# A change to a kernel

A Trainium2 kernel in raw Bass. Each change is traced through the code before it is run; then its result is given, and at the end why.

## The inputs

From the reference program:

~~~python
D_MODEL = 2048
BATCH = 1
SEQ = 256
DEPTH = 1
MIX_WIDTH = D_MODEL
DIFF_WIDTH = MIX_WIDTH // 2
MLA_WIDTH = MIX_WIDTH - DIFF_WIDTH
DIFF_HEAD_DIM = 64
DIFF_V_DIM = 2 * DIFF_HEAD_DIM
DIFF_HEADS = DIFF_WIDTH // DIFF_V_DIM
DIFF_ROT_DIM = DIFF_HEAD_DIM // 4
ROPE_THETA = 500000.0
LAMBDA_INIT_STD = 0.1
MLA_V_DIM = 128
MLA_HEADS = MLA_WIDTH // MLA_V_DIM
MLA_NOPE_DIM = 128
MLA_ROPE_DIM = 64
MLA_ROPE_THETA = 10000.0
Q_LORA_RANK = D_MODEL // 4
KV_LORA_RANK = D_MODEL // 8
D_FF = 4 * D_MODEL
Q_BLOCK = 128
NORM_EPS = 1e-6
N_MOD = 6
DIFF_Q_COLS = DIFF_HEADS * 2 * DIFF_HEAD_DIM
DIFF_K_COLS = DIFF_HEADS * 2 * DIFF_HEAD_DIM
DIFF_V_COLS = DIFF_HEADS * DIFF_V_DIM
IN_COLS = DIFF_Q_COLS + DIFF_K_COLS + DIFF_V_COLS + Q_LORA_RANK + KV_LORA_RANK + MLA_ROPE_DIM
HEAD_DIM = 128
MOBA_HEADS = 8
MOBA_BLOCK = 256
MOBA_TOPK = 3
DSA_HEADS = 8
IDX_HEADS = 16
IDX_DIM = 64
DSA_TOPK_MAX = 256
D_FF_2 = 4 * D_MODEL
ROPE_THETA_2 = 10000.0
Q_CHUNK = 32
RMS_EPS = 1e-6
def setup_inputs(seed=0):
    out = dict(first_inputs(seed))
    for name, value in second_inputs(seed + 1).items():
        if name != "x":
            out[name + "_2"] = value
    return out
def setup_inputs(seed=0):
    import zlib
    import numpy as np
    out = dict(_drawn_inputs(seed))
    spreads = {}
    factors = {'g_norm_mix': 5.476,
     'lambda_q1': 3.966,
     'lambda_k1': 5.527,
     'lambda_q2': 8.0,
     'lambda_k2': 8.0,
     'g_diff_sub': 4.765,
     'g_q_a': 8.0,
     'g_kv_a': 6.742,
     'g_norm_ffn': 2.827,
     'g_pre_mix_2': 2.905,
     'g_post_mix_2': 16.339,
     'g_pre_ffn_2': 49.662,
     'g_post_ffn_2': 89.151}
    for name, (base, spread) in spreads.items():
        noise = np.random.default_rng([zlib.crc32(name.encode()), seed]).standard_normal(out[name].shape)
        drawn = base * np.exp(spread * noise) if base else spread * noise
        out[name] = __import__('jax').numpy.asarray(drawn.astype(out[name].dtype))
    for name, factor in factors.items():
        out[name] = (out[name] * factor).astype(out[name].dtype)
    return out
~~~

## The kernel

This version passes the check below. Parts that the changes do not touch are left out, as marked.

~~~python
from contextlib import ExitStack
import numpy as np
import concourse.bass as bass
from concourse import mybir
ALU = mybir.AluOpType
ACT = mybir.ActivationFunctionType
AX = mybir.AxisListType
F32 = mybir.dt.float32
F32R = mybir.dt.float32r
I32 = mybir.dt.int32
P = 128
D = 2048
S = 256
QT = S // P
KT = D // P
# ... lines 16 to 19 left out
Q_RANK, KV_RANK = D // 4, D // 8
FF = 4 * D
QUARTERS = FF // D
# ... lines 23 to 31 left out
NC = 512
CHUNK = CK * NC
FULL, HALF = KT // CK, KT // CK // 2
# ... lines 35 to 37 left out
ADA = 2
OPEN = 4
BLOCKS = 4
PAIRS, LEAD = 3, 3
# ... lines 42 to 48 stand in the diff
              ("qb", 4, 4 * (Q_RANK // P // CK)), ("kvb", 4, 4), ("out1", 8, 4 * FULL), ("ff1", 8 * QUARTERS, 8 * FULL * QUARTERS),
              ("qk2a", 4, 4 * FULL), ("v2a", 2, 2 * FULL), ("qi2", 2, 2 * FULL), ("ki2", 1, FULL),
              ("qk2b", 4, 4 * FULL), ("v2b", 2, 2 * FULL), ("gates", 8, 8 * FULL), ("moba", 4, 4 * HALF), ("dsa", 4, 4 * HALF), ("o2", 4, 4 * FULL),
              ("ff2", 8 * QUARTERS, 8 * FULL * QUARTERS)]
    first, chunk, group = {}, 0, 0
    for name, groups, chunks in phases:
        first[name] = (chunk, group)
# ... lines 56 to 58 left out
def constants():
    def turn(dim, half, width=P):
        m = np.zeros((P, P), np.float32)
        for j in range(P):
            r = j % dim
            if r < half:
                m[j + half, j] = -1.0
            elif r < 2 * half:
                m[j - half, j] = 1.0
# ... lines 68 to 106 left out
def build(nc, A, out, at):
    first = plan()
# ... lines 109 to 112 left out
    w_ada = [flat("w_ada"), flat("w_ada_2")]
# ... lines 114 to 117 left out
    with ctx:
        def sb(name, shape, dt=F32):
            return ctx.enter_context(nc.sbuf_tensor(name, shape, dt))
        def sem(name):
            return ctx.enter_context(nc.semaphore(name))
# ... lines 123 to 132 left out
        mods = sb("mods", [P, 2 * N_MOD * KT])
        silu = sb("silu", [P, 3 * KT])
# ... lines 135 to 141 left out
        work = sb("work", [P, 7, 4 * S])
        with nc.sbuf_tensor("proj", [P, 56, S], F32) as proj:
# ... lines 144 to 146 left out
        ps = ctx.enter_context(nc.psum_tensor("ps", [P, 8, 512], F32))
# ... lines 148 to 150 left out
        ident, ones = const("ident"), const("ones")
# ... lines 152 to 161 left out
        silu_wide = work[:, 2, 0:32 * KT].rearrange("p (k n) -> p k n", n=32)
        mod_rows = work[:, 2, NC:2 * NC]
        block_rows = [work[:, 3, 0:NC], mod_rows]
        diff_pT = work[:, 5, :].rearrange("p (k j n) -> p k j n", k=QT, j=2)
        pair_tiles = [[ada_ring[0][:, :], ada_ring[1][:, :]], [work[:, 0, :], work[:, 1, :]],
# ... lines 167 to 189 left out
        start_ring += pair_tiles[0:2]
# ... lines 191 to 198 left out
        gain_diagonal = [work[:, 1, u * NC:(u + 1) * NC].rearrange("p (j n) -> p j n", n=P) for u in range(2)]
        token_squares = work[:, 6, 64:64 + 4 * QT].rearrange("p (t q) -> p t q", t=QT)
        x2_tok = work[:, 2:6, :].rearrange("p (t a) n -> p t (a n)", t=QT)
# ... lines 202 to 207 left out
        ada_landed = [[sem(f"ada_landed{e}{i}") for i in range(ADA)] for e in range(2)]
        gate_landed = [sem(f"gate_landed{i}") for i in range(3)]
        late_landed = [[sem(f"late_landed{e}{i}") for i in range(ADA)] for e in range(2)]
        hi_ready, lo_ready, weights_used = sem("hi_ready"), sem("lo_ready"), sem("weights_used")
        group_out = sem("group_out")
        squared, ff_hi, gate_exp, gate_plus, gated = (sem(n) for n in ("squared", "ff_hi", "gate_exp", "gate_plus", "gated"))
        tile_done, tile_out, tile_squared = (sem(n) for n in ("tile_done", "tile_out", "tile_squared"))
        first_copied, ff_summed, down_half = (sem(n) for n in ("first_copied", "ff_summed", "down_half"))
        ada_used, acc_cleared, seg_reduced, mod_ready = (sem(n) for n in ("ada_used", "acc_cleared", "seg_reduced", "mod_ready"))
        wide_ready, rows_summed, rows_copied = sem("wide_ready"), sem("rows_summed"), sem("rows_copied")
# ... lines 218 to 224 stand in the diff
                      + [proj[:, 8 + 4 * k:12 + 4 * k, :].rearrange("p t n -> p (t n)") for k in range(4)])
        scale_landed = [sem(f"scale_landed{i}") for i in range(6)]
        pair_landed = [sem(f"pair_landed{i}") for i in range(PAIRS)]
# ... lines 228 to 242 left out
        turned, rope_step, roped, scored, masked, row_max, neg_max, exp_done, inv_sum, second_scaled, probs_ready = (
            sem(n) for n in ("turned", "rope_step", "roped", "scored", "masked", "row_max", "neg_max", "exp_done",
                             "inv_sum", "second_scaled", "probs_ready"))
        p_turned, pT_ready, pv_done, o_stored = (sem(n) for n in ("p_turned", "pT_ready", "pv_done", "o_stored"))
        dn_sq, dn_sum, dn_diagonal, dn_spread, dn_normed, dn_hi = (
            sem(n) for n in ("dn_sq", "dn_sum", "dn_diagonal", "dn_spread", "dn_normed", "dn_hi"))
# ... lines 249 to 262 left out
        for b in range(2, BLOCKS):
            tile_after.update({TILES * b + m: PER_BLOCK * (b - 1) + c for m, c in enumerate((-1, 0, 0, 1, 1, 2, 3, 3))})
        turn_after = {6: 1}
        turn_after.update({PER_BLOCK * (b - 1) + 4: b for b in range(2, BLOCKS)})
        tiles_issued = {0: (8,), 1: (9,), 2: (10,), 3: (11, 12), 4: (13,), 7: (14,), 8: (15,)}
# ... lines 268 to 275 stand in the diff
        half_tiles = [proj[:, a:a + 4, :].rearrange("p t n -> p (t n)") for a in (24, 28, 32, 48)]
        half_landed = [sem(f"half_landed{i}") for i in range(RING)]
        half_used = sem("half_used")
# ... lines 279 to 285 left out
        def landed(n):
            return 16 * sum(PARTS.get(m, 1) for m in range(n % RAW, n + 1, RAW))
# ... lines 288 to 311 left out
            b = 4 * ((g - first[base][1]) % 2)
            return ps[:, b:b + 4, :]
        OUT1 = [(4 * h + q, q, HALF * h + c) for h in range(2) for q in range(4) for c in range(HALF)]
# ... lines 315 to 320 stand in the diff
        BATCHES = QT * IDX_HEADS // 4
        def index_batches(g):
            return {} if not 1 <= g <= BATCHES // 2 else {1: 2 * g - 2, 6: 2 * g - 1}
# ... lines 324 to 328 left out
        for name, tiles in NORMS:
            adds0[name] = count
            count += {"mix": 3}.get(name, 0)
# ... lines 332 to 351 left out
        def _(sp):
            sp.dma_start(xtok(), A["x"][0].rearrange("(t p) d -> p t d", p=P)).then_inc(x_landed, 16)
            def block_tile(u):
                b, m = u // TILES, u % TILES
                if u >= START:
                    sp.wait_ge(ada_used, ADA * (u - START + 1))
                for t in range(2):
# ... lines 359 to 364 stand in the diff
                for dst, src in parts:
                    sp.dma_start(dst, src).then_inc(raw_landed[n % RAW], 16)
                if n - LEAD in pair_after:
                    ada_pair(pair_after[n - LEAD])
                for h in halves_after.get(n - SPLIT, ()):
                    ada_half(h)
            def ada_half(h):
                k, u, half = h // ADA, h % ADA, D // ADA
                if h == RING - 1:
                    sp.wait_ge(acts_ready, split_done["mix"])
                elif h < RING:
                    sp.wait_ge(ada_used, ADA * 2 * KT)
                else:
                    sp.wait_ge(half_used, h - RING + 1)
                sp.dma_start(half_tiles[h % RING], w_ada[0][k * P:(k + 1) * P, 3 * D + u * half:3 * D + (u + 1) * half])\
                    .then_inc(half_landed[h % RING], 16)
            def ada_pair(p):
                if p < PAIRS - 1:
# ... lines 383 to 390 stand in the diff
            def scale_half(m):
                k, u, half = m // 2, m % 2, D // ADA
                if m < 2:
                    sp.wait_ge(ada_used, ADA * 4 * KT)
                elif m < 4:
                    sp.wait_ge(scored, 8)
                elif m < 6:
                    sp.wait_ge(pv_done, 4)
                else:
                    sp.wait_ge(ada_used, ADA * 4 * KT + m - 5)
                sp.dma_start(scale_tiles[m % 6], w_ada[0][k * P:(k + 1) * P, 4 * D + u * half:4 * D + (u + 1) * half])\
# ... lines 402 to 409 left out
            def loop(phase, w, col, pairs, per=FULL):
                n0 = first[phase][0]
                with sp.Fori(0, pairs) as i:
# ... lines 413 to 420 left out
            for n in range(STARTED):
                start_chunk(n)
                if n == 3:
                    sp.dma_start(consts[:, EARLY:], A["consts"][:, EARLY:]).then_inc(tables_landed, 16)
                for u in tiles_issued.get(n, ()):
# ... lines 426 to 444 left out
                chunk(n, 0, (slot(n), tiled["w_kv_b"][:, :, c * NC:(c + 1) * NC]))
            for p, (g, q, c) in enumerate(OUT1):
                n = first["out1"][0] + p
# ... lines 448 to 453 stand in the diff
                    with sp.Fori(0, 2) as i:
                        groups(n0, q * (8 * FULL) + i * (2 * FULL), w1, q * D + i * (2 * NC), FULL)
                    with sp.Fori(0, 2) as i:
# ... lines 457 to 473 left out
            for q in range(4):
                sp.wait_ge(y_copied, QT * (q + 1))
                sp.dma_start(out[0][:, q * NC:(q + 1) * NC].rearrange("(t p) n -> p t n", p=P), y_tok[:, :, q * NC:(q + 1) * NC])\
                    .then_inc(out_stored, 16)
            sp.wait_ge(out_stored, 16 * 4)
# ... lines 479 to 489 left out
        def _(pool):
# ... lines 491 to 497 left out
            half = D // ADA
            def ada_tile(ring, landed, used, w, seg, row):
                for u in range(ADA):
                    pool.wait_ge(ada_used, used + u + 1)
                    pool.dma_start(ring[u][:, :], w[row, seg * D + u * half:seg * D + (u + 1) * half]).then_inc(landed[u], 16)
# ... lines 503 to 507 left out
            def gate_segment(s):
                w, seg = w_ada[s // N_MOD], s % N_MOD
                for m in range(ADA * KT):
# ... lines 511 to 513 left out
                    pool.wait_ge(ada_used, ADA * (KT * s - 2) + u + 1 if m < 3 else ADA * KT * s + m - 2)
# ... lines 515 to 521 left out
            def output_segment(s):
                w, seg, n0 = w_ada[s // N_MOD], s % N_MOD, KT * s
                for k in range(KT):
                    if k == 1:
                        pool.wait_ge(pv_done, STEP0 + STEPS)
# ... lines 527 to 539 left out
            for k, inv in enumerate(("inv_m", "inv_d")):
                link(nc.gpsimd.tensor_scalar(ang[0], pos, const(inv), None, ALU.mult))
                for s, lead in enumerate((0.25, 0.0)):
                    a = tables[:, 2 * k + s, :]
                    link(nc.gpsimd.tensor_scalar(ang[1], ang[0], 1 / TWO_PI, lead, ALU.mult, ALU.add))
                    link(nc.gpsimd.tensor_scalar(ang[1], ang[1], MAGIC, None, ALU.add))
                    link(nc.gpsimd.tensor_scalar(ang[1], ang[1], -MAGIC, None, ALU.add))
                    src = ang[0]
                    for c in (c1, c2, c3):
                        link(nc.gpsimd.tensor_scalar(ang[2], ang[1], -c, None, ALU.mult))
                        link(nc.gpsimd.tensor_tensor(a, src, ang[2], ALU.add))
                        src = a
                    link(nc.gpsimd.tensor_scalar(a, a, lead * TWO_PI, EDGE, ALU.add, ALU.min))
                    step[0] += 1
                    nc.gpsimd.tensor_scalar(a, a, -EDGE, None, ALU.max).then_inc(pool_step, 1)
                    pool.wait_ge(pool_step, step[0])
            nc.gpsimd.memset(ang[2], 0.0).then_inc(angle_ready, 1)
# ... lines 557 to 563 stand in the diff
                if s == 11:
                    pool.wait_ge(x_updated, 8)
                    nc.gpsimd.memset(y[:, :, :], 0.0).then_inc(y_cleared, 1)
                    pool.wait_ge(seg_reduced, 9)
                    nc.gpsimd.memset(ada_acc(0), 0.0).then_inc(acc_cleared, 1)
# ... lines 569 to 572 left out
                elif s == 8:
                    gate_segment(s)
                elif s == 10:
# ... lines 576 to 579 left out
        def _(act):
            def split_chunk(n, d=0):
# ... lines 582 to 587 left out
                nc.scalar.activation(hi[n % SPLIT][:, 0:k], raw[n % RAW][:, 0:k], ACT.Copy).then_inc(hi_ready, 1)
            def group(n, g, per=FULL, d=0, dg=0, kind="plain", up=0, dup=0, tile=None, batches={}, after={}):
# ... lines 590 to 595 left out
                if kind == "up":
# ... lines 597 to 599 left out
                    nc.scalar.activation(halves(cross[:, :, :]), natural(wide_banks(g)[:, :, 0:S]), ACT.Copy).then_inc(first_copied, 1)
                    act.wait_ge(squared, up + 1 + dup)
                    nc.scalar.activation(f_acts[:, tile, 0:S], cross[:, :, :], ACT.Copy).then_inc(ff_hi, 1)
# ... lines 603 to 633 left out
            def copy_stats(name):
                act.wait_ge(stat_read, stat0[name] + 4)
                nc.scalar.activation(stat_rows, ps[:, 4, 0:S], ACT.Copy).then_inc(stat_copied, 1)
# ... lines 637 to 655 left out
            def norm_split(name, tile0=0, shift=None, tmp=norm_tmp):
                for q, (a, b) in enumerate(pieces_of(name)):
                    act.wait_ge(normed, split0[name] + q + 1)
                    if shift is None:
                        nc.scalar.activation(acts[:, tile0 + a:tile0 + b, 0:S], tmp[:, a:b, :], ACT.Copy).then_inc(n_hi, 1)
# ... lines 661 to 672 left out
            nc.scalar.activation(silu[:, 0:2 * KT], vecs[:, c0:c0 + 2 * KT], ACT.Exp, scale=-1.0).then_inc(silu_exp, 1)
            for t in range(QT):
                for q in range(4):
                    act.wait_ge(x_turned, 4 * t + q + 1)
                    nc.scalar.activation(xT[:, 4 * q:4 * q + 4, t * P:(t + 1) * P],
                                         ps[:, 4 * t + q, :].rearrange("p (j n) -> p j n", n=P), ACT.Copy).then_inc(x_ready, 1)
# ... lines 679 to 682 left out
            def copy_rows(seg):
                act.wait_ge(ada_used, ADA * KT * (seg + 1))
                act.wait_ge(turned_block, BLOCKS) if seg == 2 else act.wait_ge(seg_reduced, seg - 2)
                nc.scalar.activation(mod_rows, ps[:, 6, :], ACT.Copy).then_inc(rows_copied, 1)
            def copy_block(i):
                act.wait_ge(ada_used, ADA * TILES * (i + 1))
                if i >= 2:
                    act.wait_ge(turned_block, i - 1)
                nc.scalar.activation(block_rows[i % 2], ps[:, 6 + i % 2, :], ACT.Copy).then_inc(rows_block, 1)
# ... lines 692 to 725 left out
            def diff_pT_copy(i, t):
                act.wait_ge(p_turned, 2 * i + t + 1)
                nc.scalar.activation(diff_pT[:, :, :, t * P:(t + 1) * P],
                                     ps[:, (7, 4)[t], :].rearrange("p (k j n) -> p k j n", k=QT, j=2), ACT.Copy).then_inc(pT_ready, 1)
            def diff_store(i):
                act.wait_ge(pv_done, i + 1)
# ... lines 732 to 741 left out
            def copy_sums(*segs):
                for seg in segs:
                    act.wait_ge(rows_summed, SUMMED[seg])
                    nc.scalar.activation(SUM_ROWS[seg], ps[:, SUM_BANK[seg], :], ACT.Copy).then_inc(rows_copied, 1)
# ... lines 746 to 759 left out
            def head_squares():
                act.wait_ge(o_stored, 4)
                for h in range(2):
                    nc.scalar.activation(work[:, h, :], proj[:, DQ + 4 * h:DQ + 4 * h + 4, :], ACT.Square).then_inc(dn_sq, 1)
            def head_hi():
                for h in range(2):
                    act.wait_ge(dn_normed, h + 1)
                    nc.scalar.activation(acts[:, 4 * h:4 * h + 4, 0:S], work[:, 4 + h, :].rearrange("p (j n) -> p j n", n=S), ACT.Copy).then_inc(dn_hi, 1)
# ... lines 768 to 773 left out
            def keys_values(c):
# ... lines 775 to 778 left out
                nc.scalar.activation(vtok(VM)[:, :, c * S:(c + 1) * S], left[:, 2:4, :], ACT.Copy).then_inc(group_out, 1)
# ... lines 780 to 795 left out
            def mla_hi(i):
                act.wait_ge(pv_done, KINDS["mla"][0] + i + 1)
                nc.scalar.activation(acts[:, 8 + 4 * i:12 + 4 * i, 0:S], mla_out(i), ACT.Copy).then_inc(o_hi, 1)
# ... lines 799 to 805 left out
            def step_pT_copy(i, t):
                act.wait_ge(p_turned, 2 * (STEP0 + i) + t + 1)
                nc.scalar.activation(pT[:, 0:t + 1, :, t * P:(t + 1) * P],
                                     step_banks(i, t)[:, 0:t + 1, :].rearrange("p k (j n) -> p k j n", n=P), ACT.Copy).then_inc(pT_ready, 1)
            def step_store(i):
                act.wait_ge(pv_done, STEP0 + i + 1)
                nc.scalar.activation(proj[:, QUERY[i]:QUERY[i] + 4, :], step_out(i), ACT.Copy).then_inc(o_stored, 1)
# ... lines 813 to 815 left out
            def heads_hi(i):
                act.wait_ge(weights_used, first["moba"][0] - FULL + 2 * i + 2)
                act.wait_ge(o_stored, 4 + i + 1)
                nc.scalar.activation(acts[:, 4 * i:4 * i + 4, 0:S], proj[:, QUERY[i]:QUERY[i] + 4, :], ACT.Copy).then_inc(o_hi, 1)
            def gated_hi(q):
# ... lines 821 to 823 left out
                nc.scalar.activation(acts[:, 4 * q:4 * q + 4, 0:S], proj[:, GATE[q]:GATE[q] + 4, :], ACT.Copy).then_inc(o_hi, 1)
            def output_square(q):
                act.wait_ge(group_out, first["out1"][1] + OUT1[out1_done[q]][0] + 1)
# ... lines 827 to 831 left out
            hooks.update({out1_done[q] + 1: lambda q=q: output_square(q) for q in range(3)})
            hooks[18] = warm_root
            hooks[27] = lambda: copy_sums(4)
            for p in range(len(OUT1)):
                split_chunk(first["out1"][0] + p + SPLIT)
                if p in hooks:
                    hooks[p]()
# ... lines 839 to 845 stand in the diff
                def up_groups(n, g, k, dn, dg, dk):
                    with act.Fori(0, 2) as i:
                        for u in range(2):
# ... lines 849 to 904 left out
            def copy_x2(q):
                for t in range(QT):
                    act.wait_ge(x2_turned, QT * q + t + 1)
                    nc.scalar.activation(x2_tok[:, t, q * NC:(q + 1) * NC], ps[:, X2_BANKS[q][t], :], ACT.Copy).then_inc(x2_copied, 1)
# ... lines 909 to 935 left out
        def _(dve):
# ... lines 937 to 949 left out
            def ada(u, n, place, d=0, dcol=None, pairs=0):
# ... lines 951 to 967 left out
                dve.wait_ge(ada_used, ADA * (n - 1) + u + 1 + d * ADA)
                V.scalar_tensor_tensor(part, tile[:, :].unsqueeze(1), col, part, ALU.mult, ALU.add).then_inc(ada_used, 1)
# ... lines 970 to 974 left out
            def finish_row(seg):
                dve.wait_ge(seg_reduced, seg - 1)
                b = VEC["b_ada"] + seg * KT
                V.tensor_tensor(mods[:, seg * KT:(seg + 1) * KT].rearrange("p (j c) -> p j c", c=4),
                                ps[:, TURN_BANK.get(seg, 7), :].rearrange("p (c j n) -> p n j c", c=4, j=4)[:, 0],
                                vecs[:, b:b + KT].rearrange("p (j c) -> p j c", c=4), ALU.add).then_inc(mod_ready, 1)
# ... lines 981 to 1030 left out
            def up(tile, k, dk):
                def run(left):
                    dve.wait_ge(first_copied, k + 1 + dk)
                    V.tensor_tensor(halves(cross[:, :, :]), halves(cross[:, :, :]), natural(left[:, :, S:2 * S]), ALU.add).then_inc(ff_summed, 1)
# ... lines 1035 to 1040 left out
            def down_wide(tile, k, dk):
                def run(left):
                    V.tensor_tensor(halves(y[:, tile, :]), halves(y[:, tile, :]), natural(left[:, :, 0:S]), ALU.add).then_inc(down_half, 1)
                    dve.wait_ge(down_half, k + 1 + dk)
                    V.tensor_tensor(halves(y[:, tile, :]), halves(y[:, tile, :]), natural(left[:, :, S:2 * S]), ALU.add).then_inc(group_out, 1)
                return run
            def down_tokens(part):
                def run(left):
                    V.tensor_tensor(halves(y_tok[:, :, part]), halves(y_tok[:, :, part]), natural(left), ALU.add).then_inc(group_out, 1)
                return run
            def gates(tile, k):
                def run(left):
                    dve.wait_ge(gate_exp, k + 1)
                    V.tensor_scalar(cross[:, :, :], cross[:, :, :], 1.0, None, ALU.add).then_inc(gate_plus, 1)
# ... lines 1055 to 1061 left out
            def add_gated(tile, other, k):
                def run(left):
# ... lines 1064 to 1066 left out
                    V.tensor_tensor(proj[:, tile, :], proj[:, tile, :], cross[:, :, :], ALU.add).then_inc(group_out, 1)
# ... lines 1068 to 1070 left out
            def add_squares(name, q):
                dve.wait_ge(sq_ready, piece0[name] + q + 1)
                if q:
                    if adds0[name] + q > 1:
                        dve.wait_ge(sq_added, adds0[name] + q - 1)
                    V.tensor_tensor(sq_sum, sq_sum, sq_piece[q % 2][:, :, :], ALU.add).then_inc(sq_added, 1)
# ... lines 1077 to 1080 left out
            def inverse_root(total, share, dst, mean, tmp):
                roots[0] += 1
                V.tensor_scalar(mean, total, share, EPS, ALU.mult, ALU.add).then_inc(mean_ready, 1)
# ... lines 1084 to 1129 left out
            def rope(x, cos, sin, bank=4):
# ... lines 1131 to 1137 left out
                V.tensor_tensor(x, x, cross[:, 0:n, :], ALU.add).then_inc(roped, 1)
# ... lines 1139 to 1148 left out
            def rope_sum(x, cos):
# ... lines 1150 to 1152 left out
                V.tensor_tensor(x, x, cross[:, 0:x.shape[1], :], ALU.add).then_inc(shift_roped, 1)
# ... lines 1154 to 1174 left out
            V.tensor_copy(silu_wide[:, :, :], silu[:, 0:KT].unsqueeze(2).to_broadcast([P, KT, 32])).then_inc(wide_ready, 1)
# ... lines 1176 to 1187 left out
            V.tensor_reduce(lam_work[0:1, 128:130], lam_work[0:1, 0:128].rearrange("p (a n) -> p a n", a=2), AX.X, ALU.add).then_inc(lam_exp_in, 1)
            dve.wait_ge(vecs_ready, 2)
            def finish_block(b):
                rows = lambda v: v.rearrange("p (s k) -> p k s", s=2)[:, BLOCK_KT * b:BLOCK_KT * (b + 1), :]
                dve.wait_ge(turned_block, b + 1)
                V.tensor_tensor(rows(mods[:, 0:2 * KT]), ps[:, 6 + b % 2, 0:2 * BLOCK_KT].rearrange("p (k s) -> p k s", s=2),
                                rows(vecs[:, VEC["b_ada"]:VEC["b_ada"] + 2 * KT]), ALU.add).then_inc(mods_block, 1)
# ... lines 1195 to 1213 left out
            def ada_half(h):
# ... lines 1215 to 1219 left out
                else:
                    dve.wait_ge(half_used, h - 1)
                    V.scalar_tensor_tensor(part, tile, col, part, ALU.mult, ALU.add).then_inc(half_used, 1)
            def partial_sum(g):
# ... lines 1224 to 1229 left out
                else:
                    dve.wait_ge(group_out, g - OPEN + 1)
                    V.tensor_tensor(dst, dst, sums, ALU.add).then_inc(group_out, 1)
# ... lines 1233 to 1243 left out
            V.tensor_scalar(lam_work[0:1, 133:134], lam_work[0:1, 132:133], -LAMBDA_INIT, None, ALU.add).then_inc(lam_row, 1)
# ... lines 1245 to 1265 left out
            def diff_max(i, t):
                dve.wait_ge(scored, 2 * i + t + 1)
# ... lines 1268 to 1319 left out
            def head_scales():
# ... lines 1321 to 1323 left out
                for h in range(2):
                    n = HEADS * QT // 2
                    V.tensor_tensor(work[:, 2 + h, :].rearrange("p (c n) -> p c n", n=P), ident.unsqueeze(1).to_broadcast([P, n, P]),
                                    head_root[:, h * n:(h + 1) * n].unsqueeze(2).to_broadcast([P, n, P]), ALU.mult).then_inc(dn_diagonal, 1)
                link(V.tensor_scalar(gain[:, :], vec("g_diff_sub", 0), 1.0 - LAMBDA_INIT, None, ALU.mult))
            def head_norm():
                for h in range(2):
                    dve.wait_ge(dn_spread, h + 1)
                    V.scalar_tensor_tensor(work[:, 4 + h, :], proj[:, DQ + 4 * h:DQ + 4 * h + 4, :].rearrange("p j n -> p (j n)"), gain[:, 0:1],
                                           ps[:, 4 + 2 * h:6 + 2 * h, :].rearrange("p b n -> p (b n)"), ALU.mult, ALU.mult).then_inc(dn_normed, 1)
# ... lines 1334 to 1339 left out
            def scale_ada(m):
# ... lines 1341 to 1343 left out
                dve.wait_ge(ada_used, ADA * (n - 1) + u + 1)
                if m < 2:
                    V.tensor_scalar(part, tile, col, None, ALU.mult).then_inc(ada_used, 1)
                else:
                    V.scalar_tensor_tensor(part, tile, col, part, ALU.mult, ALU.add).then_inc(ada_used, 1)
# ... lines 1349 to 1371 left out
            def mla_max(i, t):
                dve.wait_ge(scored, MLA0 + 2 * i + t + 1)
# ... lines 1374 to 1388 left out
            def step_max(i, t):
# ... lines 1390 to 1393 left out
                dve.wait_ge(scored, 2 * (STEP0 + i) + t + 1)
                V.tensor_tensor(scores[t][:, :, 0:k], step_banks(i, t).rearrange("p b (j n) -> p (b j) n", n=S)[:, :, 0:k], spread(mask, 4), ALU.add).then_inc(masked, 1)
# ... lines 1396 to 1414 left out
            def index_mask(t):
                chosen = index[t][:, 0:reach(t)]
                link(V.tensor_scalar(chosen, chosen, TAKEN_BELOW, -NEG, ALU.is_lt, ALU.mult))
                link(V.scalar_tensor_tensor(chosen, chosen, NEG, causal[t][:, 0:reach(t)], ALU.add, ALU.add))
# ... lines 1419 to 1430 left out
            n0, g0 = first["out1"]
# ... lines 1432 to 1438 left out
            hooks = {0: lambda: mla_probs(0, 0), 1: lambda: mla_probs(0, 1), 6: first_low, 8: lambda: mla_probs(1, 0),
                     9: second_probs, 14: lambda: mla_low(1)}
            def third_sum():
# ... lines 1442 to 1448 stand in the diff
                if p in hooks:
                    hooks[p]()
                if p + 6 < 2 * KT:
                    scale_ada(p + 6)
                if p == len(OUT1) - 1:
                    residual_by_tile("ffn", 2, n0 + p + 1)(tile_banks(g0 + g))
                elif p == out1_last[g]:
                    dve.wait_ge(weights_used, n0 + p + 1)
                    residual(range(4 * q, 4 * q + 4), 2)(out_banks(g0 + g))
            split_chunk(n0 + len(OUT1) - 1 + SPLIT)
            dve.wait_ge(stat_ready, stat_at["ffn"] + 1)
# ... lines 1460 to 1465 stand in the diff
                with dve.Fori(0, 2) as i:
                    for u in range(2):
                        group(n + FULL * u, g + u, FULL, dn + i * (2 * FULL), dg + i * 2, adas=adas(i, u),
# ... lines 1469 to 1489 left out
            def middle_segments():
                for seg in (5, 6, 7):
                    finish_row(seg)
# ... lines 1493 to 1538 left out
            def index_sum(b):
# ... lines 1540 to 1542 left out
                for j in range(4):
# ... lines 1544 to 1546 left out
                    V.scalar_tensor_tensor(score, index_relued[b % 2][:, j, 0:reach(t)], wi[:, t, h:h + 1], score,
                                           ALU.mult, ALU.add).then_inc(ix_summed, 1)
# ... lines 1549 to 1618 left out
            def post(name, bank):
# ... lines 1620 to 1623 left out
                for q in range(4):
                    tile = slice(4 * q, 4 * q + 4)
                    link(V.tensor_tensor(y[:, tile, :], y[:, tile, :], spread(ps[:, bank, 0:S], 4), ALU.mult))
                    V.tensor_tensor(xT[:, tile, :], xT[:, tile, :], y[:, tile, :], ALU.add).then_inc(x_updated, 1)
# ... lines 1628 to 1661 left out
            def gain_tiles(h):
                if h:
                    dve.wait_ge(gain_spread, 2)
                for u in range(2):
                    j = 8 * h + 4 * u
                    V.tensor_tensor(gain_diagonal[u], ident.unsqueeze(1).to_broadcast([P, 4, P]),
                                    cols[:, 5, j:j + 4].unsqueeze(2).to_broadcast([P, 4, P]), ALU.mult).then_inc(gain_ready, 1)
# ... lines 1669 to 1687 left out
            for q in range(4):
                part = slice(q * NC, (q + 1) * NC)
                for t in range(QT):
                    V.scalar_tensor_tensor(y_tok[:, t, part], last_gained[:, t, :] if q == 3 else y_tok[:, t, part], tok(0)[:, t:t + 1],
                                           x2_tok[:, t, part], ALU.mult, ALU.add).then_inc(y_copied, 1)
        @block.tensor
        def _(pe):
            M = nc.tensor.matmul
            def idle_products(n, bank=0):
                for _ in range(n):
                    M(ps[:, bank, :], ident, consts[:, 0:NC], start=True, stop=True)
# ... lines 1699 to 1829 left out
            def sum_rows(seg, acc):
                pe.wait_ge(ada_used, ADA * KT * (seg + 1))
# ... lines 1832 to 1834 left out
            def turn_sums(*segs, ready=None):
                pe.wait_ge(rows_copied, 2 + SUMMED[segs[-1]])
# ... lines 1837 to 1866 left out
            pe.wait_ge(wide_ready, 1)
            def block_tile(u):
# ... lines 1869 to 1875 left out
                last.then_inc(ada_used, ADA)
            def turn_block(b):
                pe.wait_ge(rows_block, b + 1)
                for c in range(BLOCK_KT):
                    last = M(ps[:, 6 + b % 2, 2 * c:2 * c + 2], block_rows[b % 2][:, c * P:(c + 1) * P], const("pick_half"),
# ... lines 1881 to 1899 left out
            def turn_rows(seg):
                pe.wait_ge(rows_copied, seg - 1)
                pe.wait_ge(mods_block, BLOCKS) if seg == 2 else pe.wait_ge(mod_ready, seg - 2)
                for c in range(4):
# ... lines 1904 to 1924 stand in the diff
                block_tile(u)
                if u == 2:
                    spread_sum("mix")
                if u == START - 1:
# ... lines 1929 to 1934 left out
                    M(ps[:, 1, 0:S], ones[0:1, :], pos_f, start=True, stop=True).then_inc(pos_spread, 1)
# ... lines 1936 to 1938 left out
            for n in range(STARTED):
# ... lines 1940 to 1942 left out
                if n == 0:
                    pe.wait_ge(lam_row, 1)
                    M(ps[:, 5, 0:1], ones[0:1, :], lam_work[0:1, 133:134], start=True, stop=True).then_inc(lam_spread, 1)
                if n in turn_after:
                    turn_block(turn_after[n])
                if n in pair_after:
                    pair(pair_after[n])
# ... lines 1950 to 1956 left out
            def diff_scores(i, t):
# ... lines 1958 to 1967 left out
                last.then_inc(scored, 1)
# ... lines 1969 to 1974 left out
            def diff_values(i):
# ... lines 1976 to 1981 left out
                last.then_inc(pv_done, 1)
# ... lines 1983 to 2018 left out
            def key_turn():
                pe.wait_ge(rows_copied, 2)
# ... lines 2021 to 2046 left out
            for c in range(4):
# ... lines 2048 to 2066 left out
                if c == 1:
                    pe.wait_ge(dn_normed, 1)
# ... lines 2069 to 2087 left out
            def mla_scores(i, t):
# ... lines 2089 to 2096 left out
                last.then_inc(scored, 1)
# ... lines 2098 to 2104 left out
            def mla_values(i):
# ... lines 2106 to 2111 left out
                last.then_inc(pv_done, 1)
            def second_scores():
                mla_values(0)
                pe.wait_ge(group_out, first["out1"][1])
# ... lines 2116 to 2121 left out
            pe.wait_ge(dn_normed, 2)
# ... lines 2123 to 2154 left out
            def step_scores(i, t):
                if i == 0:
                    pe.wait_ge(shift_roped, 8 + 2 + 1)
                    pe.wait_ge(ix_relu, BATCHES)
                    if t:
                        pe.wait_ge(rows_copied, 2 + SUMMED[9])
# ... lines 2161 to 2165 left out
                for j in range(4):
                    at = (j // 2) * S
                    last = M(b[:, j % 2, at:at + reach(t)], proj[:, QUERY[i] + j, t * P:(t + 1) * P], proj[:, KEYS[i] + j, 0:reach(t)],
                             start=True, stop=True)
                last.then_inc(scored, 1)
            def step_turn(i, t):
                pe.wait_ge(probs_ready, 2 * (STEP0 + i) + t + 1)
                b = step_banks(i, t)
                for kt in range(t + 1):
                    for j in range(4):
                        last = nc.tensor.transpose(b[:, kt, j * P:(j + 1) * P], scores[t][:, PLACE[j], kt * P:(kt + 1) * P], ident)
                last.then_inc(p_turned, 1)
            def step_values(i):
# ... lines 2179 to 2181 left out
                for j in range(4):
                    for kt in range(QT):
                        h = 4 * (i % 2) + j
                        last = M(o[:, j, kt * P:S], v[:, kt, h * P:(h + 1) * P], pT[:, kt, j, kt * P:S], start=kt == 0, stop=kt == QT - 1)
                last.then_inc(pv_done, 1)
# ... lines 2187 to 2193 left out
                        {0: lambda: step_turn(i, 1), 3: lambda: step_values(i)}]
            spreads = [0]
            def spread_root(out):
# ... lines 2197 to 2210 stand in the diff
                    nc.tensor.transpose(ps[:, 7, j * P:(j + 1) * P], ident, ident)
            def quarter(n0, g0, dq, fresh=None, read=None):
                with pe.Fori(0, 2) as i:
# ... lines 2214 to 2333 left out
            def spread_gain(h):
# ... lines 2335 to 2338 left out
                for u in range(2):
                    M(ps[:, 6 + u, :], ones, gain_diagonal[u].rearrange("p j n -> p (j n)"), start=True, stop=True).then_inc(gain_spread, 1)
# ... lines 2341 to 2361 left out
~~~

## The check

Each version is built for the chip and then run in the instruction-level simulator with its race detector on. The run must end, and the outputs must be finite and agree with the reference within bounds. A version can fail by a data race, a semaphore race, a deadlock, NaN or inf, wrong values, a read of memory that it has not written, or a refusal by the build. The simulator fills memory that was never written with NaN and refuses most reads of bytes that still belong to an earlier tile.

## Change 1, to the kernel above

~~~diff
--- before.py
+++ after.py
@@ -42,7 +42,6 @@
 HALVES = 20
 MOVED = HALVES // ADA
 RING = 4
-SUM_AT = 57
 N_MOD = 6
 def plan():
     phases = [("qk1", OPEN * BLOCKS, OPEN * FULL), ("v1", 2, 2 * FULL), ("qlat", 1, FULL), ("kvlat", 1, FULL),
@@ -218,7 +217,7 @@
         SUMMED = {seg: k + 1 for k, seg in enumerate((4, 5, 6, 7, 8, 9, 10, 11))}
         SUM_BANK = {4: 5, 5: 4, 6: 5, 7: 6, 8: 6, 9: 4, 10: 6, 11: 4}
         TURN_BANK = {4: 5, 5: 7, 6: 4, 7: 5, 8: 7, 9: 4, 10: 7, 11: 7}
-        SUM_ROWS = {4: proj[:, 8:10, :], 8: proj[:, 48:50, :], 9: work[:, 0, 0:NC], 10: work[:, 0, 0:NC], 11: work[:, 0, 0:NC]}
+        SUM_ROWS = {4: work[:, 3, 0:2 * S].rearrange("p (a n) -> p a n", a=2), 8: proj[:, 48:50, :], 9: work[:, 0, 0:NC], 10: work[:, 0, 0:NC], 11: work[:, 0, 0:NC]}
         SUM_ROWS.update({5 + k: proj[:, 48 + 2 * k:50 + 2 * k, :] for k in range(3)})
         SUM_ROWS = {seg: v if seg in (9, 10, 11) else v.rearrange("p a n -> p (a n)") for seg, v in SUM_ROWS.items()}
         scale_tiles = ([ada_ring[u][:, :] for u in range(2)]
@@ -268,8 +267,12 @@
         for u in range(2 * TILES, BLOCKS * TILES):
             n = tile_after[u - START] + FULL
             tiles_issued[n] = tiles_issued.get(n, ()) + (u,)
-        pair_after = {(24 + 21 * p // 15 if p < KT else 47 + 15 * (p - KT) // (KT - MOVED - 1)): p for p in range(2 * KT - MOVED)}
-        PAIRS_AHEAD = sum(n < SUM_AT for n in pair_after)
+        pair_after = {24 + 21 * p // 15: p for p in range(KT)}
+        LATE = KT - MOVED
+        late_tiles = [proj[:, a:a + 8, :].rearrange("p t n -> p (t n)") for a in (0, 32, 40, 24, 16, 8)]
+        late_issued = {4: (0,), 18: (1,), 20: (2,), 22: (3,), 31: (4, 5)}
+        late_pair_landed = [sem(f"late_pair_landed{i}") for i in range(LATE)]
+        late_used, late_copied, late_turned, late_ready = (sem(n) for n in ("late_used", "late_copied", "late_turned", "late_ready"))
         halves_after = {37: (0,), 38: (1,), 39: (2,), 41: (3, 4), 45: (5, 6), 46: (7, 8), 47: (9, 10), 49: (11, 12), 51: (13,),
                         53: (14, 15), 54: (16, 17), 55: (18, 19)}
         half_sum = [proj[:, a:a + 4, :].rearrange("p t n -> p (t n)") for a in (44, 52)]
@@ -315,6 +318,7 @@
         out1_first = {g: min(p for p, (h, q, c) in enumerate(OUT1) if h == g) for g, q, c in OUT1}
         out1_last = {g: max(p for p, (h, q, c) in enumerate(OUT1) if h == g) for g, q, c in OUT1}
         out1_done = [max(p for p, (h, r, c) in enumerate(OUT1) if r == q) for q in range(4)]
+        LATE_BANK = 2 * ((first["out1"][1] + OUT1[-1][0] + 1) % 2)
         X2_BANKS = ((0, 1), (2, 3), (0, 1), (6, 7))
         def token_banks(u):
             return ps[:, 4 * u:4 * u + 2, :]
@@ -359,6 +363,17 @@
                     row = (2 * m + t) * P
                     both = w_ada[0][row:row + P, 0:2 * D].rearrange("p (s n) -> p s n", s=2)[:, :, b * NC:(b + 1) * NC]
                     sp.dma_start(start_ring[u % START][t].rearrange("p (s n) -> p s n", s=2), both).then_inc(start_landed[u % START], 16)
+            def late_pair(p):
+                if p == 0:
+                    sp.wait_ge(dn_normed, 2)
+                elif p < 3:
+                    sp.wait_ge(scored, 12)
+                elif p == 3:
+                    sp.wait_ge(pv_done, 6)
+                else:
+                    sp.wait_ge(ada_used, ADA * 5 * KT)
+                k = MOVED + p
+                sp.dma_start(late_tiles[p], w_ada[0][k * P:(k + 1) * P, 3 * D:4 * D]).then_inc(late_pair_landed[p], 16)
             def chunk(n, d, *parts):
                 if n >= RAW:
                     sp.wait_ge(lo_ready, n - RAW + 1 + d)
@@ -383,8 +398,8 @@
                     sp.wait_ge(ada_used, ADA * 2 * KT)
                 else:
                     last = p - PAIRS + 1
-                    sp.wait_ge(ada_used, ADA * (2 * KT + last) + (HALVES if last > PAIRS_AHEAD else 0))
-                seg, k, half = 2 + p // KT, p if p < KT else p - KT + MOVED, D // ADA
+                    sp.wait_ge(ada_used, ADA * (2 * KT + last))
+                seg, k, half = 2, p, D // ADA
                 for u in range(2):
                     sp.dma_start(pair_tiles[p % PAIRS][u], w_ada[0][k * P:(k + 1) * P, seg * D + u * half:seg * D + (u + 1) * half])\
                         .then_inc(pair_landed[p % PAIRS], 16)
@@ -448,6 +463,8 @@
                 chunk(n, 0, (slot(n), tiled["w_out"][:, CK * c:CK * c + CK, q * NC:(q + 1) * NC]))
                 if 2 <= p < 2 * KT - 4:
                     scale_half(p + 4)
+                for q in late_issued.get(p, ()):
+                    late_pair(q)
             def feed_forward(phase, w1, w2):
                 n0 = first[phase][0]
                 with sp.Fori(0, QUARTERS) as q:
@@ -557,7 +574,9 @@
             for s in range(5, 2 * N_MOD):
                 if s == 5:
                     pool.wait_ge(seg_reduced, 3)
-                    for a in range(3):
+                    for a in (0, 2, 1):
+                        if a == 1:
+                            pool.wait_ge(late_turned, 1)
                         nc.gpsimd.memset(ada_acc(a), 0.0).then_inc(acc_cleared, 1)
                     pool.wait_ge(ada_used, ADA * KT * 5)
                     nc.gpsimd.memset(y[:, :, :], 0.0).then_inc(y_cleared, 1)
@@ -839,7 +858,10 @@
             tile_squares("ffn", xT, first["out1"][1] + OUT1[out1_done[3]][0])
             copy_stats("ffn")
             root(tok(0), tok(1))
+            act.wait_ge(late_used, LATE)
+            nc.scalar.activation(mod_rows, ps[:, LATE_BANK, :], ACT.Copy).then_inc(late_copied, 1)
             act.wait_ge(mod_ready, 3)
+            act.wait_ge(late_ready, 1)
             norm_split("ffn", shift=3)
             def feed_forward(phase, up0, name, src):
                 n0, g0 = first[phase]
@@ -1442,7 +1464,9 @@
                 dve.wait_ge(mod_ready, 3)
                 ffn_scale.append(scale_cols(1, "g_norm_ffn", 4))
             ffn_scale = []
-            hooks.update({29: lambda: finish_row(4), 30: third_sum})
+            def silu_columns():
+                V.tensor_copy(silu_wide[:, :, :], silu[:, 0:KT].unsqueeze(2).to_broadcast([P, KT, 32])).then_inc(wide_ready, 1)
+            hooks.update({17: silu_columns, 29: lambda: finish_row(4), 30: third_sum})
             for p, (g, q, c) in enumerate(OUT1):
                 if p < len(OUT1) - 1:
                     split_chunk(n0 + p + SPLIT)
@@ -1460,6 +1484,10 @@
             inverse_root(stat_cols[:, 0:QT], 1.0 / D, tok(0), tok(1), tok(2))
             spread_root(tok(0))
             dve.wait_ge(mod_ready, 3)
+            dve.wait_ge(late_turned, 1)
+            shifts_3 = mods[:, 3 * KT:4 * KT].rearrange("p (j c) -> p j c", c=4)
+            V.tensor_tensor(shifts_3, shifts_3, ps[:, LATE_BANK + 1, :].rearrange("p (c j n) -> p n j c", c=4, j=4)[:, 0], ALU.add).then_inc(late_ready, 1)
+            dve.wait_ge(late_ready, 1)
             dve.wait_ge(rs_spread, 1)
             norm_split("ffn", xT, ffn_scale[0], lambda t: mod(3, t), ps[:, 5, 0:S])
             def up_groups(n, g, k, dn=0, dg=0, dk=0, adas=lambda i, u: ()):
@@ -1904,21 +1932,20 @@
                     last = nc.tensor.transpose(ps[:, 7, c * P:(c + 1) * P], mod_rows[:, c * P:(c + 1) * P], ident)
                 last.then_inc(seg_reduced, 1)
             def pair(p):
-                seg, k = 2 + p // KT, p if p < KT else p - KT + MOVED
+                k = p
                 pe.wait_ge(pair_landed[p % PAIRS], 32 * (p // PAIRS + 1))
                 if p == 0:
                     pe.wait_ge(mods_block, BLOCKS)
-                if p == KT:
-                    pe.wait_ge(rows_copied, 1)
                 for j in range(4):
                     last = M(ps[32 * j:32 * j + 32, 6, :], silu_wide[:, k, :],
-                             pair_tiles[p % PAIRS][j // 2][:, (j % 2) * NC:(j % 2 + 1) * NC], start=p in (0, KT), stop=k == KT - 1)
+                             pair_tiles[p % PAIRS][j // 2][:, (j % 2) * NC:(j % 2 + 1) * NC], start=k == 0, stop=k == KT - 1)
                 last.then_inc(ada_used, ADA)
             def sum_halves():
                 pe.wait_ge(half_used, HALVES)
+                pe.wait_ge(rows_copied, 1)
                 for j in range(4):
-                    last = M(ps[32 * j:32 * j + 32, 6, :], ones[:, 0:32], half_sum[j // 2][:, (j % 2) * NC:(j % 2 + 1) * NC], start=False, stop=False)
-                last.then_inc(ada_used, HALVES)
+                    last = M(ps[32 * j:32 * j + 32, 6, :], ones[:, 0:32], half_sum[j // 2][:, (j % 2) * NC:(j % 2 + 1) * NC], start=True, stop=True)
+                last.then_inc(ada_used, HALVES + ADA * LATE)
             def turn_half(tile, g):
                 turn("turn_diff", proj[:, tile:tile + 2, :], g, 7)
             for u in range(TILES):
@@ -2197,14 +2224,30 @@
                 spreads[0] += 1
                 pe.wait_ge(rs_diagonal, spreads[0])
                 M(out, ones, diagonal.rearrange("p t n -> p (t n)"), start=True, stop=True).then_inc(rs_spread, 1)
-            idle_products(2)
+            def late_pair(p):
+                pe.wait_ge(late_pair_landed[p], 16)
+                if p == 0:
+                    pe.wait_ge(wide_ready, 2)
+                    pe.wait_ge(group_out, first["out1"][1] + OUT1[-1][0])
+                for j in range(4):
+                    last = M(ps[32 * j:32 * j + 32, LATE_BANK, :], silu_wide[:, MOVED + p, :], late_tiles[p][:, j * NC:(j + 1) * NC],
+                             start=p == 0, stop=p == LATE - 1)
+                last.then_inc(late_used, 1)
+            late_pair(0)
+            late_pair(1)
             line_pad(80)
             piece_stats("ffn", 3)
+            late_pair(2)
             gather_stats("ffn")
-            idle_products(2)
+            for p in range(3, LATE):
+                late_pair(p)
             line_pad(32)
             spread_root(ps[:, 5, 0:S])
-            idle_products(3)
+            pe.wait_ge(late_copied, 1)
+            for c in range(4):
+                last = nc.tensor.transpose(ps[:, LATE_BANK + 1, c * P:(c + 1) * P], mod_rows[:, c * P:(c + 1) * P], ident)
+            last.then_inc(late_turned, 1)
+            idle_products(1, LATE_BANK)
             line_pad(32)
             def idle_turns():
                 for j in range(4):
~~~

### Trace

1. Hunks in order.
 - `SUM_AT` is removed.
 - `SUM_ROWS[4]` moves from proj 8:10 to `work[:, 3, 0:512]`.
 - `pair_after` keeps only 16 pairs (segment 2). Six late pairs get tiles in proj, six landing semaphores and four more semaphores.
 - `LATE_BANK` is added.
 - SP gains `late_pair`; the threshold in `ada_pair` is simplified, and late pairs are issued inside OUT1.
 - Pool's clear order becomes 0, 2, 1, with a wait on `late_turned`.
 - ACT copies the late bank into `mod_rows` and waits on `late_ready`.
 - DVE rebuilds `silu_wide` at hook 17 and adds the late rows to `mods` segment 3.
 - PE changes `pair` and `sum_halves`, and gains the late products and transposes.

2. Does `ada_used` keep its totals? Block tiles give 2·8·4 = 64. Sixteen pairs add 32, giving 96, which is what `copy_rows(2)` awaits. `sum_halves` adds `HALVES + ADA * LATE` = 20 + 12 = 32, giving 128 = `ADA * 4 * KT`. Previously six pairs gave 12 and the halves 20, the same 32. The scale pass adds 32, giving 160. Every later threshold holds.

3. Is bank 6 clean when `sum_halves` starts? The removed `rows_copied` wait from `pair(KT)` reappears in `sum_halves`. `copy_rows(2)` needs only 96, reached by pair 15 at n = 45. The products are now `start=True, stop=True`, so each of the four 32-partition quadrants is overwritten. Segment 3 then holds k = 0..9 only, and `finish_row(3)` adds the bias once. The remaining k = 10..15 are `MOVED + p` for p = 0..5. The sum is complete with no term doubled. The call site of `sum_halves` is left out; whether it names `SUM_AT` cannot be read.

4. Are the late tiles free when loaded? The scale tiles cover proj 8:24.
 - Tile 0, proj 0:8, waits `dn_normed` 2, the last printed read of the DQ tiles if DQ is 0 (its value is left out).
 - Tiles 1 and 2, proj 32:48, wait `scored` 12 = 8 diff + 4 MLA.
 - Tile 3, proj 24:32, waits `pv_done` 6 = 4 + 2.
 - Tiles 4 and 5, proj 16:24 and 8:16, wait `ada_used` 160, when all 32 scale halves have been consumed.
 
 The old `SUM_ROWS[4]` at 8:10 would have met tile 5; it has moved. The exact owners of 24:48 are left out, but the waits match the phase ends.

5. Can the SP waits starve their own producers? `late_pair(0)` at p = 4 waits on DVE work that precedes OUT1. `scored` 12 and `pv_done` 6 belong to the MLA work whose hooks end at DVE p = 14, while SP stands at p = 18 and 22, after having issued those chunks. The 160 is reached at DVE p = 25 (`p + 6 < 32`), and SP asks after chunk 31, with the last scale half issued at p = 27. No cycle appears.

6. Who writes `silu_wide` before the late products? It is `work[:, 2, 0:512]`, overwritten by `head_scales`, so the old columns are gone. Hook 17 rebuilds them and raises `wide_ready` to 2; PE waits for 2. Could an earlier reader of work row 2 still be running? The DVE has by then passed the wait `weights_used` n0+16 at p = 15, and `mla_low(1)` at 14, so the diagonal reads on PE are over. Nothing printed puts the norm temporaries there: for "mix" they coexist with the first `silu_wide`. The place of the segment 4 accumulator is left out.

7. Is the late bank free? The first OUT1 group is 16+2+1+1+4+4 = 28, and the last is 35, so `LATE_BANK` = 2·(36 % 2) = 0. `late_pair(0)` waits `group_out` 35, so group 34, the previous user of that parity, has been evacuated while group 35 is still read elsewhere. Four quadrants with `start=p == 0` each clear their own bits, as the Trainium skill describes for PSUM zero regions. ACT reads bank 0 after `late_used` 6; the transposes go to bank 1. `idle_products(1, LATE_BANK)` rewrites bank 0 after `late_copied` was awaited. The next writers are the feed-forward groups, which need activations that `norm_split` makes after `late_ready`, hence after DVE's read of bank 1.

8. Is `mod_rows` free for the late copy? Its last readers, `turn_rows(3)` and then the diagonal reads on PE, precede the late products on PE, and the Trainium skill's TensorE page says matmuls complete in program order; `late_used` therefore covers them. Transposes wait on `late_copied`. The shape [128, 512] matches four 128-wide transposes, and the add uses the same view as `finish_row`.

9. Is the in-place add to `mods` ordered? DVE waits `mod_ready` 3, then `late_turned` 1, adds, and waits for its own `late_ready` before `norm_split`. ACT waits `late_ready` too. The self-wait meets the skill's warning that DVE drain does not protect a read after write.

10. Does the three-engine chain close? PE: late 0, 1, `piece_stats`, late 2, `gather_stats`, late 3..5, `spread_root`, wait `late_copied`. ACT: `copy_stats`, `root`, wait `late_used`, copy. DVE: root, diagonal, wait `late_turned`. `spread_root` needs only ACT's root and DVE's diagonal, both earlier than the late waits. `late_copied` needs only products already issued. It closes.

11. What does Pool's order 0, 2, 1 do? The clear of accumulator 1 waits for `late_turned`, consistent with rows 2 and 3 of `work` holding `silu_wide` and `mod_rows`. If y overlaps late tiles in proj, its memset also comes after that wait, so the PE reads are done. A DVE wait that treats `acc_cleared` 2 as accumulator 1 would race; those waits are left out. Segment 4's row in work 3 is read before `seg_reduced` 3, which Pool awaits first.

12. No printed line yields a fault. The riskiest new access is the reuse of work row 2 and the proj tiles while Pool prepares the next phase; `late_turned`, awaited before accumulator 1 and y are cleared, closes it. Residual doubts are the unseen `acc_cleared` waits, the segment 4 accumulator's place, and any unseen use of `SUM_AT`. The forecast is a pass.

Verdict before the run: it passes the check (chance of passing: 69 in 100).

### Result

The version passed the check. It also gave the right result on a Trainium2 chip.

## Why change 1 passed

A near version failed with a data race:

~~~text
RaceCondition: Single-core race (core 0)
READ(work) without proper synchronization with prior op WRITE(work) which is Pool instruction #61, but this READ is only synchronized with Pool instructions through #59.
Prior Instruction I-2143 :  PL Memset out=[dt.float32@work_set+2048:[[7168, 128], [1, 2048]]] mode=Const constant=0  update:S[acc_cleared]++1
Current Instruction I-11778 :  PE Matmult wait:S[group_out]>=35 out=[dt.float32@ps_set:[[4096, 32], [1, 512]]] in=[dt.float32@proj_set:[[14336, 128], [1, 512]], dt.float32@work_set+2368:[[7168, 128], [1, 32]]] start_tensor_calc=True stop_tensor_calc=False tile_size=(128, 32) tile_position=(0, 0) 
~~~

From that version to this one:

~~~diff
--- before.py
+++ after.py
@@ -575,8 +575,9 @@
                 if s == 5:
                     pool.wait_ge(seg_reduced, 3)
-                    for a in range(3):
+                    for a in (0, 2, 1):
+                        if a == 1:
+                            pool.wait_ge(late_turned, 1)
                         nc.gpsimd.memset(ada_acc(a), 0.0).then_inc(acc_cleared, 1)
                     pool.wait_ge(ada_used, ADA * KT * 5)
-                    pool.wait_ge(late_used, LATE)
                     nc.gpsimd.memset(y[:, :, :], 0.0).then_inc(y_cleared, 1)
                 if s == 11:
@@ -1464,5 +1465,7 @@
                 ffn_scale.append(scale_cols(1, "g_norm_ffn", 4))
             ffn_scale = []
-            hooks.update({29: lambda: finish_row(4), 30: third_sum})
+            def silu_columns():
+                V.tensor_copy(silu_wide[:, :, :], silu[:, 0:KT].unsqueeze(2).to_broadcast([P, KT, 32])).then_inc(wide_ready, 1)
+            hooks.update({17: silu_columns, 29: lambda: finish_row(4), 30: third_sum})
             for p, (g, q, c) in enumerate(OUT1):
                 if p < len(OUT1) - 1:
@@ -2225,4 +2228,5 @@
                 pe.wait_ge(late_pair_landed[p], 16)
                 if p == 0:
+                    pe.wait_ge(wide_ready, 2)
                     pe.wait_ge(group_out, first["out1"][1] + OUT1[-1][0])
                 for j in range(4):
~~~

The easiest place to break is `silu_wide`, columns 0 to 511 of `work` row 2. The late products read it while Pool is clearing accumulators for the next segments.

The near version's message names the pair. I-2143, a Pool Memset of 2048 elements at `work_set+2048`, fills rows 2 and 3, since a row is 4·256 = 1024 elements. I-11778, a PE Matmult, reads at `work_set+2368`. That is 2048 + 32·10, the slice `silu_wide[:, MOVED + p, :]` with p = 0. PE had waited for `group_out` 35, and its order with Pool reached only instruction #59, short of the memset, #61.

Here Pool clears in the order `(0, 2, 1)`, and `pool.wait_ge(late_turned, 1)` stands before accumulator 1. PE raises `late_turned` on its last late transpose, after all six products. The Trainium skill says matmuls complete in program order, so that increment also follows every read of `silu_wide` and `mod_rows`.

The other half is the content. `head_scales` overwrites row 2, so `silu_columns` refills it, and `pe.wait_ge(wide_ready, 2)` orders the refill before the first product. What the stale columns alone would have given was not run.

The deciding rule, an ordering between Pool's write and PE's read, comes from the message.

The trace in hindsight. The forecast was right. Step 11, repeated in step 12, decided it: the clear of accumulator 1 waits for `late_turned`. Step 6 supplied the refill and `wide_ready` 2.

One false detail is in step 11: "rows 2 and 3 of `work` holding `silu_wide` and `mod_rows`". Both lie in row 2, at columns 0:512 and 512:1024; row 3 holds the new `SUM_ROWS[4]`.

Recounted and correct: 64, 96, 128 and 160 for `ada_used`; groups 28 and 35; `LATE_BANK` 0.

Steps resting on left-out lines include 3 (call site of `sum_halves`), 4 (value of DQ, owners of proj 24:48), 6 (norm temporaries, segment 4's accumulator), 8 (place of `turn_rows(3)`) and 11 (`acc_cleared` waits). The near message does not name the accumulator it clears, but the repair holds back only accumulator 1 of the three, so the two together place accumulator 1 at element 2048 of `work`. The pass shows that the unseen `acc_cleared` waits and any unseen use of `SUM_AT` did no harm.

To carry over. When late work reuses a scratch row that another engine clears for the next phase, check that the row is refilled before the first read and that the clear waits on an increment made after the last read.
